# A change to a kernel

A Trainium2 kernel in raw Bass. Each change is traced through the code before it is run; then its result is given, and at the end why.

## The inputs

From the reference program:

~~~python
D_MODEL = 1024
BATCH = 1
SEQ = 1024
DEPTH = 1
DEC_BATCH = 8
DEC_SEQ = 1
PAST_LEN = 256
PAGE_SIZE = 128
N_HEADS = 8
HEAD_DIM = 64
V_DIM = 2 * HEAD_DIM
QK_WIDTH = N_HEADS * 2 * HEAD_DIM
ATTN_WIDTH = N_HEADS * V_DIM
ROPE_THETA = 10000.0
Q_BLOCK = 128
POOL_WINDOWS = (2, 4, 8, 16)
POOL_GROUPS = len(POOL_WINDOWS)
POOL_GROUP_DIM = 128
POOL_WIDTH = POOL_GROUPS * POOL_GROUP_DIM
POOL_OUT_DIM = D_MODEL // POOL_GROUPS
POOL_BUF = max(POOL_WINDOWS) - 1
N_BRANCHES = 2
IN_COLS = 2 * QK_WIDTH + ATTN_WIDTH + POOL_WIDTH + N_BRANCHES * D_MODEL
N_GROUPS = 4
EXPERTS_PER_GROUP = 4
N_EXPERTS = N_GROUPS * EXPERTS_PER_GROUP
TOP_K_IN_GROUP = 2
EXPERT_FF = D_MODEL // 4
LN_EPS = 1e-5
SUBLN_EPS = 1e-5
N_MOD = 6
kernel_name = "hybrid_pool_diffattn_hmoe_decode_step"
~~~

The reference program's inputs, by name, type and shape:

~~~text
x_prompt: float32 [1, 1024, 1024]
x_sample: float32 [8, 1, 1024]
cache_k: float32 [1, 20, 128, 8, 2, 64]
cache_v: float32 [1, 20, 128, 8, 128]
state_pool: float32 [1, 8, 15, 512]
page_table: int32 [8, 2]
c_prompt: float32 [1, 1024]
c_sample: float32 [8, 1024]
w_ada: float32 [1, 1024, 6144]
b_ada: float32 [1, 6144]
w_in: float32 [1, 1024, 5632]
lambda_q1: float32 [1, 64]
lambda_k1: float32 [1, 64]
lambda_q2: float32 [1, 64]
lambda_k2: float32 [1, 64]
subln_g: float32 [1, 128]
w_pool: float32 [1, 4, 128, 256]
pool_scale: float32 [1, 1024]
w_out: float32 [1, 1024, 1024]
ln1_g: float32 [1, 1024]
ln1_b: float32 [1, 1024]
w_group: float32 [1, 1024, 4]
b_group: float32 [1, 4]
w_router: float32 [1, 1024, 16]
b_router: float32 [1, 16]
w_e_gate: float32 [1, 16, 1024, 256]
w_e_up: float32 [1, 16, 1024, 256]
w_e_down: float32 [1, 16, 256, 1024]
ln2_g: float32 [1, 1024]
ln2_b: float32 [1, 1024]
~~~

## The kernel

This version passes the check below. Parts that the changes do not touch are left out, as marked.

~~~python
from contextlib import ExitStack
import numpy as np
import concourse.bass as bass
from concourse import mybir
F32 = mybir.dt.float32
F32R = mybir.dt.float32r
BF16 = mybir.dt.bfloat16
I32 = mybir.dt.int32
U32 = mybir.dt.uint32
ALU = mybir.AluOpType
ACT = mybir.ActivationFunctionType
AX = mybir.AxisListType
P = 128
D = 1024
KC = D // P
SEQ = 1024
NS = 8
T = SEQ + NS
PIECE = T // 3
NT = SEQ // P
H = 8
# ... lines 22 to 36 left out
SLOT_TILES = (2 * T + NE * (P - 1)) // P
# ... lines 38 to 43 left out
for _n, _w in (("ident", 128), ("mask", 128), ("tri", 128), ("half", 2), ("lane", 8), ("delta", 64), ("coef_a", 1), ("coef_b", 1),
               ("corr", 64), ("sel", 8), ("tok", 9), ("start", SLOT_TILES), ("valid", 9), ("dec", 4), ("eps", 1), ("ones", 128), ("row", 128)):
# ... lines 46 to 49 left out
def constants():
# ... lines 51 to 68 left out
    valid = np.ones((P, NT + 1))
# ... lines 70 to 72 left out
    put("eps", EPS)
    put("ones", 1.0)
# ... lines 75 to 81 left out
    def __init__(self, sem, per, first=0):
        self.sem, self.per, self.first = sem, per, first
    def wait(self, eng, h, k):
        eng.wait_ge(self.sem, h * self.per + (self.first + k + 1))
    def wait_first(self, eng, k):
        eng.wait_ge(self.sem, k + 1)
class Again:
    def __init__(self, sem, last):
        self.sem, self.last = sem, last
    def wait(self, eng, value):
        eng.wait_ge(self.sem, self.last + value)
class Chain:
    def __init__(self, eng, sem):
        self.eng, self.sem, self.base, self.n = eng, sem, 0, 0
# ... lines 96 to 118 left out
def _build(nc, ctx, I, O):
# ... lines 120 to 123 left out
    def dram(name, shape, dt=F32):
        return nc.dram_tensor(name, shape, dt, kind="Internal").ap()
# ... lines 126 to 145 left out
    def const(name):
        a, b = CONST_COLS[name]
        return cst[:, a:b]
    ident, ones = const("ident"), const("ones")
    S = ctx.enter_context(nc.psum_tensor("S", [P, 2048], F32))
    T0 = ctx.enter_context(nc.psum_tensor("T0", [P, 512], F32))
    AB = ctx.enter_context(nc.psum_tensor("AB", [P, 1024], F32))
    OB = ctx.enter_context(nc.psum_tensor("OB", [P, 512], F32))
    TB = [T0, AB[:, 0:512]]
    PB = AB[:, 512:1024]
    Sb = [S[:, 512 * i:512 * i + 512] for i in range(4)]
# ... lines 157 to 170 left out
    ks = smp.take(8)
    sE = smp.take(16, 8, 2)
    sT = smp.take(32, 2, 16)
    wsum = smp.take(16, 2, 8)
    dgw = smp.take(8)
    stat = smp.take(12, 2, 6)
    mv = smp.take(2)
    rstd1 = smp.take(1)
    pt = sb("pt", [1, 16], I32)
    mod_d = dram("mod_d", [9, NMOD * D])
# ... lines 181 to 186 stand in the diff
    x_p = I["x_prompt"].rearrange("b s d -> (b s) d")
    x_s = I["x_sample"].rearrange("b s d -> (b s) d")
    w_in = I["w_in"][0].rearrange("(k p) n -> p k n", p=P)
    w_ada = I["w_ada"][0].rearrange("(k p) n -> p k n", p=P)
    y_p = O[0].rearrange("b s d -> (b s) d")
    y_s = O[1].rearrange("b s d -> (b s) d")
    nk_p = O[2].rearrange("l b (t p) h m d -> (l b) p t h (m d)", p=P)
    nv_p = O[3].rearrange("l b (t p) h d -> (l b) p t h d", p=P)
    nk_s = O[5].rearrange("l b s h m d -> (l s) b h (m d)")
    nv_s = O[6].rearrange("l b s h d -> (l s) b h d")
# ... lines 197 to 207 left out
    cossin = f.take(2 * T, 2, T)
# ... lines 209 to 234 left out
    hT = [r.take(KC * T, KC, T) for _ in range(2)]
# ... lines 236 to 252 left out
    f.take(2 * T)
    ubuf = [f.take(16 + T) for _ in range(2)]
    sA = f.take(16 + SEQ)
    sB = f.take(16 + SEQ)
    pooled = f.take(T)
    poolo = [f.take(T) for _ in range(2)]
# ... lines 259 to 269 left out
    plr = [r1.take(T) for _ in range(2)]
# ... lines 271 to 288 left out
    f.take(2 * T)
# ... lines 290 to 292 left out
    gate0 = [f.take(PIECE) for _ in range(2)]
    gate1 = f.take(T)
    poolc = f.take(T)
    O32 = f.take(T)
    sqr = f.take(T)
# ... lines 298 to 300 left out
    q32, k32, v32 = f.take(T), f.take(T), f.take(T)
    assert f.at - 3 * T >= ada_one + KC * AW // 2 - KC * P
    swp = [f.take(PIECE) for _ in range(2)]
# ... lines 304 to 311 left out
    qb = sqr[:, 0:1024].rearrange("p (b f) -> p b f", b=8)
# ... lines 313 to 318 left out
    def ev(name, per, first=0):
        return Event(sem(name), per, first)
    s_ready, smax, exp_done, comb = ev("s_ready", 8), ev("smax", 8), ev("exp_done", 8), ev("comb", 8)
    t_ready, wt_hi, wt_lo, pv_done = ev("t_ready", 10), ev("wt_hi", 10), ev("wt_lo", 10), ev("pv_done", 10)
    o_copied = ev("o_copied", 4)
    kt_ready, kt_copied = ev("kt_ready", 5), ev("kt_copied", 5)
    qk_hi, qk_lo, v_hi, v_lo = ev("qk_hi", 1), ev("qk_lo", 1), ev("v_hi", 1), ev("v_lo", 1)
    sT_done, sT_ready = ev("sT_done", 1), ev("sT_ready", 1)
    q_st, qb_landed = sem("q_stored"), sem("q_everywhere")
    smx_done, sexp_done, pn_done = ev("smx_done", 1), ev("sexp_done", 1), ev("pn_done", 1)
# ... lines 329 to 335 stand in the diff
    poolc_landed = sem("poolc_landed")
    mg_st = sem("merged_stored")
    kout_st, vout_st, kvs_st = sem("kout_stored"), sem("vout_stored"), sem("kvs_stored")
    def at(a, n=D):
        return F[:, a:a + n]
    mt32 = [at(a).rearrange("p (k n) -> p k n", k=KC) for a in (0, 1024, 2064)]
    x3 = [at(3088), at(4112)]
    y3 = at(5136)
    x1t = [at(6160), at(17128)]
    g1b, l1g, l1b, sc2b, sh2b = at(7872), at(18160), at(16096), at(19192), at(20216)
# ... lines 346 to 358 left out
    lanes_ready, lanes_copied = Again(pnT_ready.sem, H), Again(w8_done.sem, H)
    assert f.at <= NF - 18 * SLOT_TILES - P
    r3 = Pool_(R, NR)
    wo = [r3.take(KC * D, KC, D) for _ in range(2)]
    r3.at = 2 * KC * T
    mhl = [[r3.take(D, KC, P) for _ in range(2)] for _ in range(3)]
    WB = [AB[:, :], S[:, 0:1024], S[:, 1024:2048]]
    off3 = resum[:, 0:1]
    TABLES = 13
    def at3(n):
        t = NT if n == 0 else n - 1
        return t, NS if n == 0 else P
# ... lines 371 to 377 stand in the diff
    m_hi, m_lo = sem("m_hi"), sem("m_lo")
    wout_ready, wout_used = sem("wout_ready"), sem("wout_used")
    var_done, std_done = sem("var_done"), sem("std_done")
    h2_done = sem("h2_done")
    x1_st, h2_st = [sem(f"x1_st{i}") for i in range(2)], [sem(f"h2_st{i}") for i in range(2)]
    h2T_ready, h2T_copied, rl_ready = sem("h2T_ready"), sem("h2T_copied"), sem("rl_ready")
    x1_ready = sem("x1_ready")
    w12 = sb("w12", [P, 18], F32)
    w1c, w2c = w12[:, 0:9], w12[:, 9:18]
    slot = [sb(f"slot{i}", [P, 9], U32) for i in range(2)]
# ... lines 388 to 456 left out
    x5_landed = [Again(ld_c, 48), Again(ld_x, 16 * 9), Again(ld_small, 16 * 8)]
    y5_landed = [Again(s_, 16 * (SLOT_TILES // 2)) for s_ in xg_landed] + [Again(sem(f"y5_landed{i}"), 0) for i in range(2, NT + 1)]
    out_st = Again(stT_ready, 1)
    tab5 = sem("tab5")
    mul5, sum5 = Again(h_full, 16), Again(ld_pool, 16)
    square_done, std5, mean_done, total_done = Again(h_hi, 17), Again(h_lo, 16), Again(xT_done, 16), Again(modT_copied, EARLY)
    out_ready, unit5 = Again(ada_done, NADA), Again(uT_copied, 8)
# ... lines 464 to 473 left out
    def kind(g):
        h, c = chunk_of(g // 3)
        return h, 3 * c + g % 3
    def step_pieces(h, i):
        first = 9 + 15 * h
        if h == H - 1:
            return [first + j for j in ((0,), (1,), (2,), (3,), (4, 5), (), (), ())[i]]
        return [first + j for j in ((0, 1), (2, 3), (4, 5), (6, 7), (8, 9), (10,), (11, 12), (13, 14))[i]]
    PBANK = (PB, TB[1])
    UBANK = (TB[1], TB[1], TB[1], Sb[0])
# ... lines 484 to 490 stand in the diff
        eng.wait_ge(w_hi.sem, U_CHUNKS + s + 1)
        eng.wait_ge(w_lo.sem, U_CHUNKS + s + 1)
    def raw_landed(s):
        return 16 * (U_CHUNKS // 2 + s // 2 + 1)
    def copied(eng, g):
        eng.wait_ge(piece_copied.sem, 3 * U_CHUNKS + g + 1)
    def ready(eng, g):
        eng.wait_ge(piece_ready.sem, 3 * U_CHUNKS + g + 1)
    def block_rows(h, i):
        return Wt[:, (8 * h + i) % 3, :]
# ... lines 501 to 508 left out
    def _(sp):
        with nc.allow_non_contiguous_dma(reason="small tables by feature"):
# ... lines 511 to 515 left out
            def ada(n):
# ... lines 517 to 522 left out
                sp.dma_start(badab[b][0:9, 0:AW], I["b_ada"][:, col:col + AW].to_broadcast([9, AW])).then_inc(ld_ada[b], 16)
# ... lines 524 to 536 left out
            for m, name in enumerate(("lambda_q1", "lambda_k1", "lambda_q2", "lambda_k2")):
                sp.dma_start(lamv[:, m, :], I[name].to_broadcast([P, 64])).then_inc(ld_small, 16)
# ... lines 539 to 573 left out
            def swap(g):
                h, n = kind(g)
                turn = 6 * h + n
                cols = slice((n % 3) * PIECE, (n % 3 + 1) * PIECE)
# ... lines 578 to 589 left out
                kt_copied.wait(sp, h, 1)
                sp.dma_start(nk_p[0, :, :, h:h + 1, :].rearrange("p t a d -> p t (a d)"), kout).then_inc(kout_st, 16)
                kt_copied.wait(sp, h, 4)
                sp.dma_start(nv_p[0, :, :, h:h + 1, :].rearrange("p t a d -> p t (a d)"), vt32).then_inc(vout_st, 16)
                sp.dma_start(nk_s[0, :, h:h + 1, :].rearrange("b a d -> b (a d)"), kso).then_inc(kvs_st, 16)
                sp.dma_start(nv_s[0, :, h:h + 1, :].rearrange("b a d -> b (a d)"), vso).then_inc(kvs_st, 16)
            def merged_stored(h):
                merged.wait(sp, h, 0)
                sp.dma_start(mg_d[h], poolc).then_inc(mg_st, 16)
            def queries_stored(h):
# ... lines 600 to 611 stand in the diff
                if k >= 5:
                    sp.wait_ge(wo_lo, k - 4)
                    sp.wait_ge(wo_hi, k - 4)
                sp.dma_start(wo32[b], wov[:, k, :]).then_inc(wo_landed[b].sem, 16)
            def columns3(n):
                b, (t, rows) = n % 3, at3(n)
                heads = 7 if n < 4 else 8
                if n >= 4:
                    sp.wait_ge(mg_st, 16 * H)
                if n >= 3:
# ... lines 622 to 631 left out
            def first_w_out():
# ... lines 633 to 639 left out
                table(brg[:, 0:4], I["b_group"].to_broadcast([P, 4]))
                table(brg[:, 4:20], I["b_router"].to_broadcast([P, 16]))
# ... lines 642 to 646 left out
            def first_columns():
                columns3(0)
                columns3(1)
                table(g1b, mod_d[0:1, 2 * D:3 * D].to_broadcast([P, D]))
            def last_tables():
# ... lines 652 to 654 left out
                table(l1b, I["ln1_b"].to_broadcast([P, D]))
# ... lines 656 to 662 left out
                for k, dst, src in ((5, l1g, I["ln1_g"]), (6, sc2b, mod_d[0:1, 4 * D:5 * D]), (7, sh2b, mod_d[0:1, 3 * D:4 * D])):
                    sp.wait_ge(wo_hi, k + 1)
                    sp.wait_ge(wo_lo, k + 1)
                    table(dst, src.to_broadcast([P, D]))
# ... lines 667 to 673 left out
            page_of = [sp.value_load(pt[0:1, n:n + 1], min_val=0, max_val=N_PHYS - 1) for n in range(16)]
            sp.wait_ge(ada_done, NADA)
            pages(0, ck, k_landed)
            sp.wait_ge(u_st, 16 * 8)
            for b in range(3):
                sp.wait_ge(ada_st[b], 16 * ABUF[EARLY:].count(b))
            queries_everywhere(0)
            for h in range(H):
                for i in range(8):
                    if i == 1:
# ... lines 684 to 689 stand in the diff
                        merged_stored(h - 1)
                    if i == 5:
                        if h < H - 1:
                            queries_everywhere(h + 1)
                        if h:
                            sp.wait_ge(mg_st, 16 * h)
                        else:
                            for b in range(2):
                                sp.wait_ge(pool_st[b], 16 * 4)
                        sp.dma_start(poolc, pool_d[h]).then_inc(poolc_landed, 16)
# ... lines 700 to 765 left out
            sp.dma_start(g2b, mod_d[0:1, 5 * D:6 * D].to_broadcast([P, D])).then_inc(tab5, 16)
            sp.dma_start(l2g, I["ln2_g"].to_broadcast([P, D])).then_inc(tab5, 16)
            sp.dma_start(l2b, I["ln2_b"].to_broadcast([P, D])).then_inc(tab5, 16)
# ... lines 769 to 786 left out
            for t in range(NT + 1):
                out_ready.wait(sp, t + 1)
                sp.dma_start(y_p[t * P:(t + 1) * P, :] if t < NT else y_s, ya[t][0:P if t < NT else NS, :]).then_inc(out_st.sem, 16)
                if t == 2:
                    sp.dma_start(x5[NT][0:NS, :], x1_d[SEQ:T, :]).then_inc(x5_landed[2].sem, 16)
# ... lines 792 to 794 left out
    def _(pe):
        mm, tr = nc.tensor.matmul, nc.tensor.transpose
        def mm3(out, w, m, start=True, stop=True):
            mm(out, w[0], m[1], start=start, stop=False)
            mm(out, w[1], m[0], start=False, stop=False)
            return mm(out, w[0], m[0], start=False, stop=stop)
        pe.wait_ge(ld_c, 48)
        pe.wait_ge(silu_done, 1)
        for k in range(KC):
            last = tr(TB[0][:, 9 * k:9 * k + 9], crow[0:9, k * P:(k + 1) * P], ident[0:9, 0:9])
        last.then_inc(cT_done, 1)
        pe.wait_ge(cT_copied, 1)
        def ada(n, bank):
            pe.wait_ge(ld_ada[ABUF[n]], 32 * ada_turn(n))
            for k in range(KC):
                for j in range(LANES):
                    last = mm(bank[32 * j:32 * j + 9, 0:LW], sTc[:, k, :], adaw[ABUF[n]][:, k, LW * j:LW * j + LW],
                              start=(k == 0), stop=(k == KC - 1), skip_group_check=True)
# ... lines 813 to 820 left out
        def x_columns(q):
            for m in range(4 * q, 4 * q + 4):
# ... lines 823 to 826 left out
                for t in range(4):
                    last = tr(TB[m % 2][:, t * P:(t + 1) * P], xr[:, 4 * (m % 2) + t, (m // 2) * P:(m // 2 + 1) * P], ident)
                last.then_inc(xT_done, 1)
        for n in range(EARLY):
            if n >= 4:
                pe.wait_ge(ada_row, n - 3)
            ada(n, Sb[n % 4])
# ... lines 834 to 843 left out
        def late(n):
# ... lines 845 to 847 left out
            bank = Sb[2 + n % 2]
            for k in range(KC):
                for j in range(LANES):
                    last = mm(bank[32 * j:32 * j + 9, 0:LW], sTc[:, k, :], adaw[ABUF[n]][:, k, LW * j:LW * j + LW],
                              start=(k == 0), stop=(k == KC - 1), skip_group_check=True)
# ... lines 853 to 856 left out
        def piece(b, s, bank, low):
            x = [t[:, :, s * PIECE:(s + 1) * PIECE] for t in hT]
            for k in range(KC):
                mm(bank[:, 0:PIECE], whl[b][0][:, k, :], x[1][:, k, :], start=(k == 0), stop=False)
                mm(bank[:, 0:PIECE], whl[b][0][:, k, :], x[0][:, k, :], start=False, stop=False)
            low()
            for k in range(KC):
                last = mm(bank[:, 0:PIECE], whl[b][1][:, k, :], x[0][:, k, :], start=False, stop=(k == KC - 1))
            return last
        def state_columns():
            pe.wait_ge(ld_pool, 16)
            for g in range(4):
                last = tr(TB[0][:, 120 * g:120 * g + 120], stt[0:120, g * P:(g + 1) * P], ident[0:120, 0:120])
            last.then_inc(stT_ready, 1)
        def turn_u(g):
# ... lines 872 to 875 left out
            tr(UBANK[g][0:NS, P:2 * P], ubuf[g % 2][:, 16 + SEQ:16 + T], ident).then_inc(uT_ready, 1)
        def pooling(g):
            pe.wait_ge(pool_split, 2 * (g + 1))
            pe.wait_ge(pl_hi, 2 * (g + 1))
            for c in range(2):
                for s in range(3):
# ... lines 882 to 884 left out
                    mm3(POOLBANK[n][:, 0:PIECE], [w[:, c * P:(c + 1) * P] for w in wpr],
                        [x[:, s * PIECE:(s + 1) * PIECE] for x in plr]).then_inc(pool_ready, 1)
        for g in range(4):
            w_hi.wait_first(pe, g)
            for s in range(3):
# ... lines 890 to 892 left out
                piece(g % 2, s, Sb[n % 2], lambda: w_lo.wait_first(pe, g)).then_inc(piece_ready.sem, 1)
# ... lines 894 to 913 left out
        def kv_rows(h, n):
# ... lines 915 to 919 left out
            bank = Sb[1 + 2 * (n % 2)]
# ... lines 921 to 924 left out
            else:
                tr(bank[0:NS, 0:P], k32[:, SEQ:T], ident)
                last = tr(bank[0:NS, P:2 * P], v32[:, SEQ:T], ident)
            last.then_inc(kt_ready.sem, 1)
        def scores(h, i):
            if i:
                exp_done.wait(pe, h, i - 1)
            else:
                qk_hi.wait(pe, h, 0)
                qk_lo.wait(pe, h, 0)
# ... lines 935 to 941 stand in the diff
                for x, y in ((0, 1), (1, 0), (0, 0)):
                    for m in range(2):
                        half = slice(HD * m, HD * m + HD)
                        mm(S[:, m * SEQ + a:m * SEQ + a + n], qhl[x][half, i * P:(i + 1) * P], khl[y][half, a:a + n],
                           start=(x == 0 and y == 1), stop=(x == 0 and y == 0), skip_group_check=True)
            for m in range(2):
                last = mm(S[:, m * SEQ + i * P:m * SEQ + L], identb[:, :], maskb[:, :], start=False, stop=True, skip_group_check=True)
            last.then_inc(s_ready.sem, 1)
        def turn(h, n):
            p, g = group(n)
# ... lines 952 to 958 stand in the diff
            elif n == 3:
                sexp_done.wait(pe, h, 0)
            elif n == 5:
                w8_done.wait(pe, h, 0)
            elif n == 6:
                osT_copied.wait(pe, h, 0)
            else:
                wt_lo.wait(pe, h, n - 1)
            below = ((0, 0), (0, 1), (1, 1)) if g == p else ((0, 0), (0, 1), (1, 0), (1, 1))
            for place, (j, t) in enumerate(below):
                last = tr(TB[0][:, place * P:(place + 1) * P],
                          block_rows(h, 2 * p + t)[:, (2 * g + j) * P:(2 * g + j + 1) * P], ident)
            last.then_inc(t_ready.sem, 1)
        def product(h, n):
            p, g = group(n)
            if n == 0:
                v_lo.wait(pe, h, 0)
                if h:
                    o_copied.wait(pe, h - 1, 3)
            elif g == 0:
                o_copied.wait(pe, h, p - 1)
            wt_lo.wait(pe, h, n)
            for j in range(2):
                skip = P if g == p and j == 1 else 0
                last = mm3(OB[:, skip:256], [v[:, 2 * g + j, :] for v in vhl], [w[:, 256 * j:256 * j + 256 - skip] for w in wt[n % 2]],
                           start=(g == 0 and j == 0), stop=(g == p and j == 1))
            last.then_inc(pv_done.sem, 1)
        def squares(h):
# ... lines 987 to 999 stand in the diff
            for j in range(2):
                tr(TB[0][0:16, j * P:(j + 1) * P], sT[:, j, :], ident)
            mm(TB[0][0:16, PAST:PAST + 1], sE[:, :, :], ones[:, 0:1], start=True, stop=True).then_inc(sT_ready.sem, 1)
        def page_columns(h):
            pn_done.wait(pe, h, 0)
            wt_lo.wait(pe, h, 4)
            for j in range(2):
                tr(TB[0][:, j * 16:j * 16 + 16], ps32[0:16, j * P:(j + 1) * P], ident[0:16, 0:16])
            mm(TB[0][0:NS, 32:33], const("sel")[0:16, :], ps32[0:16, PAST:PAST + 1], start=True, stop=True).then_inc(pnT_ready.sem, 1)
        def page_values(h):
            w8_done.wait(pe, h, 0)
            wt_lo.wait(pe, h, 5)
            pe.wait_ge(v_landed, (h + 1) * 256)
            mm(TB[0][0:NS, 0:P], dgw[0:NS, :], vso, start=True, stop=False, skip_group_check=True)
            for r in range(4):
                for j in range(4):
                    last = mm(TB[0][32 * j:32 * j + NS, 0:P], W8[:, 4 * r + j, :], KV[:, 4 * r + j, :],
                              start=(r == 0 and j > 0), stop=(r == 3), skip_group_check=True)
            last.then_inc(os_ready.sem, 1)
        def sample_columns(h):
            os_copied.wait(pe, h, 0)
            mm(TB[0][:, 0:NS], os32, const("lane"), start=True, stop=True).then_inc(osT_ready.sem, 1)
        def unit(n, k, halves=(0, 1)):
            rows = at3(n)[1]
            if k == 0:
# ... lines 1025 to 1029 left out
                else:
                    exp_done.wait(pe, H - 1, 7)
                if n == 2 and 0 in halves:
                    ln_done.wait(pe, H - 1, 0)
            if k == KC - 1:
                mb_hi.wait(pe, n + 1)
                mb_lo.wait(pe, n + 1)
# ... lines 1037 to 1050 left out
        for h in range(H):
            for i in range(8):
# ... lines 1053 to 1055 left out
                def filler():
                    if todo:
                        todo.pop(0)()
                scores(h, i)
                if i == 0:
                    filler()
# ... lines 1062 to 1068 left out
                    filler()
# ... lines 1070 to 1077 left out
                        product(h - 1, 7)
                if i == 1:
                    if h:
                        turn(h - 1, 8)
                    filler()
                    if h:
                        product(h - 1, 8)
                        turn(h - 1, 9)
                    filler()
                    if h:
                        product(h - 1, 9)
# ... lines 1089 to 1097 stand in the diff
                    filler()
                if i == 4:
                    turn(h, 1)
                    filler()
                    product(h, 1)
                    turn(h, 2)
                    filler()
                    product(h, 2)
                if i == 5:
                    page_rows(h)
                    filler()
                if i == 6:
                    turn(h, 3)
                    filler()
                    product(h, 3)
                    turn(h, 4)
                    filler()
                    product(h, 4)
                    page_columns(h)
                if i == 7:
                    turn(h, 5)
                    filler()
                    product(h, 5)
                    page_values(h)
                    filler()
# ... lines 1123 to 1141 left out
        def project(n, q, ks):
# ... lines 1143 to 1147 left out
            if n == 3 and ks[-1] == KC - 1:
                mb_hi.wait(pe, 4)
                mb_lo.wait(pe, 4)
# ... lines 1151 to 1164 left out
        def router(n):
# ... lines 1166 to 1169 left out
            for r in range(2):
                for j in range(4):
                    last = mm(lane_bank[n % 2][32 * j:32 * j + 32, 0:rows], wrg_wide[4 * r + j], h2T[:, 4 * r + j, 0:rows],
                              start=(r == 0), stop=(r == 1), skip_group_check=True)
            last.then_inc(lanes_ready.sem, 1)
        def logits(n):
            t, rows = at3(n)
            lanes_copied.wait(pe, n + 1)
            mm(OB[0:rows, 20 * t:20 * t + 20], lane_sum[n % 2][:, 0:rows], lane_sel, start=True, stop=True, skip_group_check=True).then_inc(rl_ready, 1)
# ... lines 1179 to 1197 left out
        turn_rows3(8, 1, Sb[0])
# ... lines 1199 to 1202 left out
        mm(TB[1][:, 0:160], onesb[:, :], Mb[:, :], start=True, stop=True)
        mm(T0[:, 0:160], trib[:, :], Mb[:, :], start=True, stop=True).then_inc(pos_ready, 1)
        for c in range(2):
            pe.wait_ge(onehots, c + 1)
            for t in range(NT + 1):
                n, rows = 9 * c + t, P if t < NT else NS
                last = mm(OB[:, 0:SLOT_TILES], row_hot[0:rows, n, :], tile_tok[0:rows, n, :], start=(n == 0), stop=(n == 17))
        last.then_inc(idx_ready, 1)
        stage_end(pe, 1)
        def turn_rows(n, b, landed, later):
# ... lines 1213 to 1215 left out
            for k in range(KC):
                last = tr(TB[k // 4][:, (k % 4) * P:(k % 4 + 1) * P], xg[b][:, k * P:(k + 1) * P], ident)
# ... lines 1218 to 1220 left out
        def gate_up(n, b, later):
# ... lines 1222 to 1225 left out
            for q in range(2):
# ... lines 1227 to 1229 left out
                for k in range(4 * q, 4 * q + 4):
                    last = mm3(Sb[b], [x[:, k, :] for x in hg[b]], [w[:, k, :] for w in gu[b]], start=(k == 0), stop=(k == KC - 1))
# ... lines 1232 to 1239 left out
        def down(n, b, later):
# ... lines 1241 to 1246 left out
            for q in range(2):
                for c in range(2):
                    last = mm3(Sb[2 + q], [a[:, c, :] for a in aT], [w[:, c, 512 * q:512 * q + 512] for w in dn[b]],
                               start=(c == 0), stop=(c == 1))
            last.then_inc(dn_used, 1)
        def tile4(n, b, landed, before, more=True):
# ... lines 1253 to 1260 left out
        for c in range(2):
            for t in range(NT + 1):
                n, rows = 9 * c + t, P if t < NT else NS
                last = mm(PB[:, 0:SLOT_TILES], row_hot[0:rows, n, :].bitcast(F32), tile_w[0:rows, n, :], start=(n == 0), stop=(n == 17))
# ... lines 1265 to 1277 left out
        for t in range(NT + 1):
# ... lines 1279 to 1283 left out
            for q in range(2):
                cols = slice(512 * q, 512 * q + 512)
                mm(bank[0:rows, cols], aident[0:rows, 0:rows], x5[t][0:rows, cols], start=True, stop=False)
            mul5.wait(pe, t + 1)
            for q in range(2):
                cols = slice(512 * q, 512 * q + 512)
                last = mm(bank[0:rows, cols], ident[0:rows, 0:rows], ya[t][0:rows, cols], start=False, stop=True)
            last.then_inc(sum5.sem, 1)
    @block.scalar
    def _(act):
# ... lines 1294 to 1297 left out
        def act_(out, in_, func=ACT.Copy, **kw):
            return nc.scalar.activation(out, in_, func, **kw)
# ... lines 1300 to 1309 left out
        for m in range(16):
            h_hi_part(m)
            if m == 11:
                act.wait_ge(lam_sum, 1)
                act_(lamt[:, 0:2], lamt[:, 2:4], ACT.Exp).then_inc(lam_exp, 1)
                w_split(0)
        act.wait_ge(hs_ready, 1)
        act_(hT[0][:, :, SEQ:T], hs32).then_inc(h_hi, 1)
# ... lines 1318 to 1335 left out
        def pool_rows(g):
            for c in range(2):
# ... lines 1338 to 1340 left out
                for s in range(3):
                    n = 3 * ch + s
                    act.wait_ge(pool_ready, n + 1)
                    act_(poolo[c][:, s * PIECE:(s + 1) * PIECE], POOLBANK[n][:, 0:PIECE], ACT.Copy, scale=pscale[:, ch:ch + 1])\
# ... lines 1345 to 1347 left out
        def late(n):
# ... lines 1349 to 1351 left out
            for j in range(LANES):
                last = act_(modrow[ABUF[n]][0:9, LW * j:LW * j + LW], Sb[2 + n % 2][32 * j:32 * j + 9, 0:LW])
            last.then_inc(late_copied, 1)
        def split(s):
            act.wait_ge(w_landed[s % 2], raw_landed(s))
            if s >= 2:
                ready(act, 3 * (s - 2) + 2)
            act_(whl[s % 2][0], wraw2[s % 2]).then_inc(w_hi.sem, 1)
        def take(g):
            h, n = kind(g)
            cols = slice((n % 3) * PIECE, (n % 3 + 1) * PIECE)
# ... lines 1363 to 1369 stand in the diff
                if h < H - 1:
                    merged.wait(act, h - 1, 0)
                else:
                    kt_ready.wait(act, h, 4)
            ready(act, g)
            bank = PBANK[g % 2][:, 0:PIECE]
            if n < 9:
                act_((q32, k32, v32)[n // 3][:, cols], bank).then_inc(piece_copied.sem, 1)
            elif n < 12:
                turn = 3 * h + n - 9
# ... lines 1380 to 1386 left out
                act_(gate0[turn % 2] if h < H - 1 else q32[:, cols], bank, ACT.Tanh, scale=0.5).then_inc(piece_copied.sem, 1)
            else:
                act_((gate1 if h < H - 1 else k32)[:, cols], bank, ACT.Tanh, scale=0.5).then_inc(piece_copied.sem, 1)
            if g % 3 == 2 and g // 3 + 2 < N_CHUNKS and g != 8:
                split(g // 3 + 2)
        def rows(h, n):
# ... lines 1393 to 1402 left out
            bank = Sb[1 + 2 * (n % 2)]
# ... lines 1404 to 1408 left out
        def operands_qk(h):
# ... lines 1410 to 1412 left out
            act_(qhl[0], q32[:, 0:SEQ], ACT.Copy, scale=SCALE)
            act_(khl[0], k32[:, 0:SEQ]).then_inc(qk_hi.sem, 1)
        def operands_v(h):
# ... lines 1416 to 1418 left out
            act_(vhl[0], vt32).then_inc(v_hi.sem, 1)
        def exps(h, i):
# ... lines 1421 to 1424 left out
            act_(Pr[:, 0, 0:L], S[:, 0:L], ACT.Exp, bias=nmax[:, 0:1], accum_out=esum[:, 0:1])
            act_(Pr[:, 1, 0:L], S[:, SEQ:SEQ + L], ACT.Exp, bias=nmax[:, 1:2], accum_out=esum[:, 1:2]).then_inc(exp_done.sem, 1)
        def weights(h, n):
# ... lines 1428 to 1430 left out
            act_(wt[n % 2][0][:, 0:turned(n)], TB[0][:, 0:turned(n)]).then_inc(wt_hi.sem, 1)
        def outputs(h, p):
            pv_done.wait(act, h, (p + 1) * (p + 2) // 2 - 1)
            if p == 0 and h:
                merged.wait(act, h - 1, 0)
            act_(O32[:, 256 * p:256 * p + 256], OB[:, 0:256]).then_inc(o_copied.sem, 1)
        def squares(h):
            o_copied.wait(act, h, 3)
            osT_copied.wait(act, h, 0)
            if h < H - 1:
# ... lines 1441 to 1449 stand in the diff
            smx_done.wait(act, h, 0)
            act_(ps32[0:16, 0:PAST + 1], TB[0][0:16, 0:PAST + 1], ACT.Exp, scale=SCALE, bias=snm[0:16, :], accum_out=sss[0:16, :]).then_inc(sexp_done.sem, 1)
        def sample_rows(h):
            os_ready.wait(act, h, 0)
            for j in range(4):
                last = act_(os32[32 * j:32 * j + NS, :], TB[0][32 * j:32 * j + NS, 0:P])
            last.then_inc(os_copied.sem, 1)
        def sample_columns(h):
            osT_ready.wait(act, h, 0)
            act_(O32[:, SEQ:T], TB[0][:, 0:NS]).then_inc(osT_copied.sem, 1)
# ... lines 1460 to 1471 left out
        def last_hi(n):
            t, rows = at3(n)
            act_(mhl[n % 3][0][:, 7, 0:rows], poolc[:, t * P:t * P + rows]).then_inc(mb_hi.sem, 1)
# ... lines 1475 to 1477 left out
        for g in range(4):
# ... lines 1479 to 1483 left out
            for s in range(3):
                n = 3 * g + s
                piece_ready.wait_first(act, n)
                act_(ubuf[g % 2][:, 16 + s * PIECE:16 + (s + 1) * PIECE], Sb[n % 2][:, 0:PIECE]).then_inc(piece_copied.sem, 1)
# ... lines 1488 to 1508 left out
        for h in range(H):
            for i in range(8):
                todo = step_pieces(h, i)
                def filler():
                    if todo:
                        take(todo.pop(0))
                if i == 0:
# ... lines 1516 to 1518 left out
                    filler()
# ... lines 1520 to 1523 left out
                    filler()
                    for n in range(2, 5):
                        rows(h, n)
                if i == 1:
                    if h:
                        weights(h - 1, 8)
                    exps(h, i)
                    filler()
                    if h:
                        weights(h - 1, 9)
                    filler()
                if i == 2:
                    if h:
                        outputs(h - 1, 3)
                        squares(h - 1)
                    exps(h, i)
# ... lines 1540 to 1550 stand in the diff
                    outputs(h, 0)
                    weights(h, 1)
                    exps(h, i)
                    filler()
                    weights(h, 2)
                    filler()
                    if h == H - 1:
                        w_out_hi(0)
                if i == 5:
                    outputs(h, 1)
                    exps(h, i)
                    page_exps(h)
                    filler()
# ... lines 1564 to 1567 left out
                if i == 6:
                    weights(h, 3)
                    exps(h, i)
                    filler()
                    weights(h, 4)
                    filler()
# ... lines 1574 to 1577 left out
                if i == 7:
# ... lines 1579 to 1582 left out
                    filler()
                    outputs(h, 2)
                    sample_rows(h)
                    filler()
# ... lines 1587 to 1596 left out
        inverse_rms(H - 1)
# ... lines 1598 to 1607 left out
        def deviation(n):
            rows = at3(n)[1]
            act.wait_ge(var_done, n + 1)
            act_(rstd1[0:rows, :], mv[0:rows, 1:2], ACT.Sqrt, bias=const("eps")[0:rows, :]).then_inc(std_done, 1)
        def normal(n):
# ... lines 1613 to 1616 left out
            act_(x1t[n % 2][0:rows, :], y3[0:rows, :], ACT.Identity, scale=rstd1[0:rows, :], bias=off3[0:rows, :]).then_inc(norm3_done.sem, 1)
# ... lines 1618 to 1701 left out
        columns(8, 1, Sb[0])
# ... lines 1703 to 1705 left out
        act_(rt36[0], rt36[1], ACT.Exp).then_inc(route_exp_done, 1)
        act.wait_ge(route_exp, 2)
        act_(r9[2], r9[3], ACT.Exp).then_inc(route_exp_done, 1)
# ... lines 1709 to 1716 left out
        def silu4(n, b, later):
# ... lines 1718 to 1720 left out
            act_(silu, Sb[b][:, 0:FF], ACT.Silu).then_inc(silu_ok, 1)
        def rows_out(n, b, i, st):
# ... lines 1723 to 1725 left out
            act_(yv[b], S[:, 1024:2048], ACT.Copy, scale=wslot[:, bass.ds(i + b * HALF, 1)] if not isinstance(i, int) else wslot[:, i + b * HALF:i + b * HALF + 1]).then_inc(y_copied, 1)
# ... lines 1727 to 1733 left out
        def rows_hi(n, b):
            for q in range(2):
                act.wait_ge(xgT_ready, n * 2 + (q + 1))
                act_(hg[b][0][:, 4 * q:4 * q + 4, :], TB[q][:, :].rearrange("p (a b) -> p a b", a=4)).then_inc(hg_hi, 1)
# ... lines 1738 to 1743 left out
        def tile4(n, b, i, before, more=True):
# ... lines 1745 to 1776 left out
        def squared(t):
            rows = P if t < NT else NS
            mean_done.wait(act, t + 1)
            act_(WB[t % 3][0:rows, :], WB[t % 3][0:rows, :], ACT.Square, bias=nmean5[t % 3][0:rows, :], accum_out=square5[t % 3][0:rows, :]).then_inc(square_done.sem, 1)
            square_done.wait(act, t + 1)
            act_(rstd5[t % 3][0:rows, :], square5[t % 3][0:rows, :], ACT.Sqrt, scale=1.0 / D, bias=const("eps")[0:rows, :]).then_inc(std5.sem, 1)
        act_(rstd5[0], const("eps"), ACT.Sqrt)
# ... lines 1784 to 1789 left out
    def _(dve):
# ... lines 1791 to 1803 left out
        V(nc.vector.tensor_copy(maskb[:, :], const("mask")))
        V(nc.vector.tensor_copy(identb[:, :], ident))
        V(nc.vector.tensor_copy(trib[:, :], const("tri")))
        V(nc.vector.tensor_copy(onesb[:, :], ones))
        dve.wait_ge(cT_done, 1)
        nc.vector.tensor_copy(sTc, TB[0][:, 0:72].rearrange("p (a b) -> p a b", a=8)).then_inc(cT_copied, 1)
        def h_part(m):
# ... lines 1811 to 1813 left out
            mark(TS(h32[m % 2], TB[m % 2][:, :], modT[:, 8 + m // 2, 0:1], modT[:, m // 2, 0:1], ALU.mult, ALU.add), h_full, m + 1)
# ... lines 1815 to 1825 left out
        for n in range(EARLY):
            ada_sum(n, Sb[n % 4])
# ... lines 1828 to 1845 left out
        V(TT(coef, const("coef_b"), neglam, ALU.mult))
        V(TT(coef, coef, const("coef_a"), ALU.add))
# ... lines 1848 to 1850 left out
        V(TT(hT[1][:, :, SEQ:T], hs32, hT[0][:, :, SEQ:T].bitcast(F32), ALU.subtract))
# ... lines 1852 to 1857 left out
        mark(nc.vector.tensor_copy(stall, TB[0][:, 0:480].rearrange("p (g n) -> p g n", g=4)), stT_copied, 1)
        def pooled_rows(g, win):
# ... lines 1860 to 1866 left out
            V(TT(cur[:, 16:32], cur[:, 16:32], const("corr")[:, 16 * g:16 * g + 16], ALU.mult))
            V(STT(out=pooled[:, 0:SEQ], in0=cur[:, 16:16 + SEQ], scalar=1.0 / win, in1=ub[:, 16:16 + SEQ], op0=ALU.mult, op1=ALU.subtract))
            V(rsum(ssum, stall[:, g, :].rearrange("p (b r) -> p b r", b=NS)[:, :, 16 - win:BUF]))
            us = ub[:, 16 + SEQ:16 + T]
            V(TT(ssum, ssum, us, ALU.add))
            mark(STT(out=pooled[:, SEQ:T], in0=ssum, scalar=1.0 / win, in1=us, op0=ALU.mult, op1=ALU.subtract), pooled_done, g + 1)
# ... lines 1873 to 1878 left out
        def rope(g):
            h, n = kind(g)
            turn = 6 * h + n
            cols = slice((n % 3) * PIECE, (n % 3 + 1) * PIECE)
# ... lines 1883 to 1887 left out
        def operands_qk(h):
            piece_rope.wait(dve, h, 5)
            V(nc.vector.tensor_copy(qs, q32[:, SEQ:T]))
            V(nc.vector.tensor_copy(ks, k32[:, SEQ:T]))
# ... lines 1892 to 1894 left out
        def operands_v(h):
            v_hi.wait(dve, h, 0)
# ... lines 1897 to 1905 left out
        def combine(h, i):
            L = (i + 1) * P
            exp_done.wait(dve, h, i)
# ... lines 1909 to 1915 left out
            w = rows[:, 0:L]
            V(TS(w, Pr[:, 0, 0:L], resum[:, 0:1], None, ALU.mult))
            STT(out=w, in0=Pr[:, 1, 0:L], scalar=resum[:, 1:2], in1=w, op0=ALU.mult, op1=ALU.add).then_inc(comb.sem, 1)
        def weights(h, n):
            wt_hi.wait(dve, h, n)
            cols = slice(0, turned(n))
            TT(wt[n % 2][1][:, cols], TB[0][:, cols], wt[n % 2][0][:, cols].bitcast(F32), ALU.subtract).then_inc(wt_lo.sem, 1)
        def page_products(h):
            if h == 0:
                dve.wait_ge(u_st, 16 * 8)
# ... lines 1926 to 1932 stand in the diff
                row = qb[:, 4 * q:4 * q + 4, :].rearrange("p b (o f) -> p b o f", o=1).to_broadcast([P, 4, 2, P])
                TT(kv, kv, row, ALU.mult).then_inc(qbc_used.sem, 1)
        def page_scores(h):
            qbc_used.wait(dve, h, 1)
            for j in range(PAGES):
                V(rsum(sT[:, j, :].rearrange("p (b m) -> p b m", m=2),
                       KV.rearrange("p (b j) (m d) -> p b j m d", j=2, m=2)[:, :, j]))
            V(TT(qs, qs, ks, ALU.mult))
            TT(sE, qs.rearrange("p (b o) -> p b o", o=1).to_broadcast([P, 8, 2]),
               const("half").rearrange("p (o m) -> p o m", o=1).to_broadcast([P, 8, 2]), ALU.mult).then_inc(sT_done.sem, 1)
        def page_max(h):
            sT_ready.wait(dve, h, 0)
            V(rmax(snm[0:16, :], TB[0][0:16, 0:PAST + 1]))
# ... lines 1946 to 1951 left out
        def page_columns(h):
            pnT_ready.wait(dve, h, 0)
            V(rsum(wsum.rearrange("p j b -> p (j b)"), TB[0][:, 0:32].rearrange("p (n m) -> p n m", m=2)))
            V(TT(W8.rearrange("p (b j) c -> p b j c", j=2),
                 const("delta").rearrange("p (b o c) -> p b o c", b=8, o=1).to_broadcast([P, 8, 2, 8]),
                 wsum.rearrange("p j (b o) -> p b j o", o=1).to_broadcast([P, 8, 2, 8]), ALU.mult))
            TS(dgw[0:NS, :], ident[0:NS, 0:NS], TB[0][0:NS, 32:33], None, ALU.mult).then_inc(w8_done.sem, 1)
        def pool_gate(h, k):
            turn = 3 * h + k
            copied(dve, 9 + 15 * h + (k if h == H - 1 else 9 + k))
            if k == 0:
                dve.wait_ge(poolc_landed, (h + 1) * 16)
            cols = slice(k * PIECE, (k + 1) * PIECE)
            STT(out=poolc[:, cols], in0=gate0[turn % 2] if h < H - 1 else q32[:, cols], scalar=1.0, in1=poolc[:, cols], op0=ALU.add, op1=ALU.mult).then_inc(gate0_used.sem, 1)
        def merge(h):
            copied(dve, 9 + 15 * h + (5 if h == H - 1 else 14))
            osT_copied.wait(dve, h, 0)
            sq_done.wait(dve, h, 0)
# ... lines 1970 to 1976 stand in the diff
        def tables3():
            chunk_split(dve, N_CHUNKS - 1)
            V(nc.vector.memset(rlv, 0.0))
            V(nc.vector.memset(Mb[:, :], 0.0))
            V(nc.vector.memset(segs, 1.0))
            V(nc.vector.memset(segs.rearrange("p (e j) -> p e j", e=16)[:, :, 0:1], 0.0))
            dve.wait_ge(tab_landed, 16 * TABLES)
            V(TT(lane_sel, ident[:, 0:20], ident[:, 32:52], ALU.add))
            for j in range(2, 4):
                V(TT(lane_sel, lane_sel, ident[:, 32 * j:32 * j + 20], ALU.add))
# ... lines 1987 to 1996 left out
        def last_lo(n):
            t, rows = at3(n)
            mb_hi.wait(dve, n + 1)
            TT(mhl[n % 3][1][:, 7, 0:rows], poolc[:, t * P:t * P + rows], mhl[n % 3][0][:, 7, 0:rows].bitcast(F32), ALU.subtract).then_inc(mb_lo.sem, 1)
# ... lines 2001 to 2152 left out
        V(TT(rlv[:, 0:NT, :], OB[:, 0:20 * NT].rearrange("p (t n) -> p t n", t=NT),
             brg.rearrange("p (o n) -> p o n", o=1).to_broadcast([P, NT, 20]), ALU.add))
        V(TT(rlv[0:NS, NT, :], OB[0:NS, 20 * NT:20 * NT + 20], brg[0:NS, :], ALU.add))
        def bc(a, n):
            return a.rearrange("p (t o) -> p t o", o=1).to_broadcast([P, 9, n])
        dec = const("dec").rearrange("p (o n) -> p o n", o=1).to_broadcast([P, 9, 4])
# ... lines 2159 to 2167 left out
        hg44 = oh_g.rearrange("p t (g o) -> p t g o", o=1).to_broadcast([P, 9, 4, 4])
# ... lines 2169 to 2176 left out
        for M, oh in ((M14, oh1), (M24, oh2)):
            V(TT(M, hg44, oh.rearrange("p t (o e) -> p t o e", o=1).to_broadcast([P, 9, 4, 4]), ALU.mult))
        V(TT(M12, M1, M2, ALU.add))
        mark(TT(Mb[:, :].rearrange("p (e j) -> p j e", e=16)[:, 1:10, :], M12, bc(const("valid"), 16), ALU.mult), m_mask, 1)
# ... lines 2181 to 2183 left out
        V(scan(pref, segs, TB[1][:, 0:160], 0.0, ALU.mult, ALU.add))
# ... lines 2185 to 2190 left out
        V(TT(slotf, slotf, base[:, 0:16].rearrange("p (o e) -> p o e", o=1).to_broadcast([P, 9, 16]), ALU.add))
# ... lines 2192 to 2200 left out
        tokens = const("tok").rearrange("p (t o) -> p t o", o=1).to_broadcast([P, 9, SLOT_TILES])
        V(TT(tile_hot, const("start").rearrange("p (o j) -> p o j", o=1).to_broadcast([P, 18, SLOT_TILES]),
             slot_b.to_broadcast([P, 18, SLOT_TILES]), ALU.is_equal))
        for c in range(2):
            half = slice(9 * c, 9 * c + 9)
            V(TT(row_hot[:, half, :], row_ids.rearrange("p (o r) -> p o r", o=1).to_broadcast([P, 9, P]),
                 slot_r[:, half, :].to_broadcast([P, 9, P]), ALU.is_equal))
# ... lines 2208 to 2214 left out
        TT(tile_w, tile_hot.bitcast(F32), w12[:, :].rearrange("p (n o) -> p n o", o=1).to_broadcast([P, 18, SLOT_TILES]), ALU.mult).then_inc(ws_ready, 1)
# ... lines 2216 to 2219 left out
        V(TT(tef, base[:, 1:17].rearrange("p (o e) -> p o e", o=1).to_broadcast([P, 32, 16]),
             const("start").rearrange("p (j o) -> p j o", o=1).to_broadcast([P, 32, 16]), ALU.is_le))
# ... lines 2222 to 2231 left out
        def gated(n, b, later):
# ... lines 2233 to 2235 left out
            TT(av, silu, Sb[b][:, FF:2 * FF], ALU.mult).then_inc(av_done, 1)
# ... lines 2237 to 2239 left out
        def rows_lo(n, b):
            for q in range(2):
                dve.wait_ge(hg_hi, n * 2 + (q + 1))
                TT(hg[b][1][:, 4 * q:4 * q + 4, :], TB[q][:, :].rearrange("p (a b) -> p a b", a=4),
# ... lines 2244 to 2248 left out
        def tile4(n, b, before, more=True):
# ... lines 2250 to 2396 left out
~~~

## The check

Each version is built for the chip and then run in the instruction-level simulator with its race detector on. The run must end, and the outputs must be finite and agree with the reference within bounds. A version can fail by a data race, a semaphore race, a deadlock, NaN or inf, wrong values, a read of memory that it has not written, or a refusal by the build. The simulator fills memory that was never written with NaN and refuses most reads of bytes that still belong to an earlier tile.

## Change 1, to the kernel above

~~~diff
--- before.py
+++ after.py
@@ -181,6 +181,7 @@
     pool_d = dram("pool_d", [8, P, T])
     mg_d = dram("mg_d", [8, P, T])
     q_d = dram("q_d", [H, NS * P])
+    rms_d = dram("rms_d", [H, T])
     x1_d = dram("x1_d", [T, D])
     h2_d = dram("h2_d", [T, D])
     y_d = dram("y_d", [SLOTS, D])
@@ -329,7 +330,7 @@
     qbc_used = ev("qbc_used", 2)
     pnT_ready, w8_done, os_ready, os_copied = ev("pnT_ready", 1), ev("w8_done", 1), ev("os_ready", 1), ev("os_copied", 1)
     osT_ready, osT_copied = ev("osT_ready", 1), ev("osT_copied", 1)
-    sq_done, ms_ready, ln_done, rst_done = ev("sq_done", 1), ev("ms_ready", 3), ev("ln_done", 3), ev("rst_done", 1)
+    sq_done, ms_ready, ln_done, rst_done = ev("sq_done", 1), ev("ms_ready", 1), ev("ln_done", 1), ev("rst_done", 1)
     gate0_used = ev("gate0_used", 3)
     merged = ev("merged", 1)
     k_landed, v_landed = sem("kpages_landed"), sem("vpages_landed")
@@ -371,7 +372,7 @@
     wo_landed = [Again(ld_ada[i], 32 * ABUF.count(i)) for i in range(3)] + [Again(swap_landed[i], 64 * 3 * H) for i in range(2)]
     x3_landed, X3 = pool_st, 16 * 4
     off3_done, norm3_done = Again(comb.sem, 8 * H), Again(wt_hi.sem, 10 * H)
-    mb_hi, mb_lo = Again(v_hi.sem, H), Again(qb_landed, 16 * H)
+    mb_hi, mb_lo = Again(v_hi.sem, H), Again(qb_landed, 16 * (2 * H - 1))
     wo_hi, wo_lo = sem("wo_hi"), sem("wo_lo")
     tab_landed = sem("tab_landed")
     m_landed = [Again(sem(f"m_landed{i}"), 0) for i in range(2)] + [Again(state_st, 16)]
@@ -484,7 +485,7 @@
     POOLBANK = [(TB[0], OB, PB)[n % 3] for n in range(18)] + [(TB[0], OB)[n % 2] for n in range(18, 24)]
     def late_after(n):
         return [EARLY + 2 + n + (n > 5) + (n > 8) + e for e in range(2 if n in (5, 8) else 1)]
-    SQBANK = (Sb[1], Sb[3], TB[0])
+    QUARTER = T // 4
     SQLAST = (Sb[2], OB, TB[0])
     LAST = 9 + 15 * (H - 1)
     def chunk_split(eng, s):
@@ -600,12 +601,17 @@
                 piece_rope.wait(sp, h, 2)
                 sp.dma_start(q_d[h].rearrange("(b f) -> f b", b=NS), q32[:, SEQ:T]).then_inc(q_st, 16)
             def queries_everywhere(h):
-                sp.wait_ge(q_st, 16 * (h + 1))
+                sp.wait_ge(q_st, 16 * max(2 * h, 1))
                 if h >= 1:
                     qbc_used.wait(sp, h - 1, 1)
                 if h >= 2:
                     merged.wait(sp, h - 2, 0)
                 sp.dma_start(sqr[:, 0:1024], q_d[h:h + 1].to_broadcast([P, NS * P])).then_inc(qb_landed, 16)
+            def rms_everywhere(h):
+                rst_done.wait(sp, h, 0)
+                sp.dma_start(rms_d[h].rearrange("(q n) -> q n", q=4), sqr[0:P:32, 0:QUARTER]).then_inc(q_st, 16)
+                sp.wait_ge(q_st, 16 * (2 * h + 3))
+                sp.dma_start(sqr, rms_d[h:h + 1].to_broadcast([P, T])).then_inc(qb_landed, 16)
             wov = I["w_out"][0].rearrange("(k p) n -> p k n", p=P)
             def w_out_chunk(k):
                 b = k % 5
@@ -684,6 +690,8 @@
                         rows_stored(h)
                         if h == H - 1:
                             first_w_out()
+                    if i == 3 and h:
+                        rms_everywhere(h - 1)
                     if i == 3 and h < H - 1:
                         queries_stored(h + 1)
                     if i == 4 and h:
@@ -935,7 +943,7 @@
                 if h:
                     exp_done.wait(pe, h - 1, 7)
             if i == 4 and h:
-                ln_done.wait(pe, h - 1, 1)
+                ln_done.wait(pe, h - 1, 0)
             L = (i + 1) * P
             for a in range(0, L, 512):
                 n = min(512, L - a)
@@ -952,7 +960,7 @@
             if g == 0:
                 comb.wait(pe, h, 2 * p + 1)
             if n == 1 and h:
-                ln_done.wait(pe, h - 1, 2)
+                ln_done.wait(pe, h - 1, 0)
             if n == 0:
                 if h:
                     wt_lo.wait(pe, h - 1, 9)
@@ -987,13 +995,16 @@
             sq_done.wait(pe, h, 0)
             if h < H - 1:
                 kt_copied.wait(pe, h + 1, 4)
-                wt_lo.wait(pe, h + 1, 0)
-            else:
-                wt_lo.wait(pe, h, 9)
-                o_copied.wait(pe, h, 3)
-                exp_done.wait(pe, h, 7)
+                for q in range(4):
+                    last = mm(Sb[1][32 * q:32 * q + 32, 0:QUARTER], ones[:, 0:32], sqr[:, q * QUARTER:(q + 1) * QUARTER],
+                              start=True, stop=True, skip_group_check=True)
+                last.then_inc(ms_ready.sem, 1)
+                return
+            wt_lo.wait(pe, h, 9)
+            o_copied.wait(pe, h, 3)
+            exp_done.wait(pe, h, 7)
             for c in range(3):
-                mm((SQBANK if h < H - 1 else SQLAST)[c][:, 0:PIECE], ones, sqr[:, c * PIECE:(c + 1) * PIECE], start=True, stop=True).then_inc(ms_ready.sem, 1)
+                mm(SQLAST[c][:, 0:PIECE], ones, sqr[:, c * PIECE:(c + 1) * PIECE], start=True, stop=True).then_inc(ms_ready.sem, 1)
         def page_rows(h):
             sT_done.wait(pe, h, 0)
             wt_lo.wait(pe, h, 2)
@@ -1089,9 +1100,9 @@
                 if i == 2:
                     turn(h, 0)
                     filler()
-                    filler()
                     if h:
                         squares(h - 1)
+                    filler()
                 if i == 3:
                     filler()
                     product(h, 0)
@@ -1363,7 +1374,7 @@
             if n in (0, 3) and h:
                 qk_lo.wait(act, h - 1, 0)
             if n == 2 and h:
-                act.wait_ge(q_st, 16 * h)
+                act.wait_ge(q_st, 16 * max(2 * h - 2, 1))
             if n in (3, 6) and h:
                 kt_ready.wait(act, h - 1, 4)
             if n == 12 and h:
@@ -1441,9 +1452,15 @@
                 qbc_used.wait(act, h + 1, 1)
             act_(sqr, O32, ACT.Square).then_inc(sq_done.sem, 1)
         def inverse_rms(h):
+            if h < H - 1:
+                ms_ready.wait(act, h, 0)
+                act_(sqr[:, 0:QUARTER], Sb[1][:, 0:QUARTER], ACT.Ln, scale=1.0 / P, bias=const("eps")).then_inc(ln_done.sem, 1)
+                ln_done.wait(act, h, 0)
+                act_(sqr[:, 0:QUARTER], sqr[:, 0:QUARTER], ACT.Exp, scale=-0.5).then_inc(rst_done.sem, 1)
+                return
             for c in range(3):
                 ms_ready.wait(act, h, c)
-                act_(sqr[:, c * PIECE:(c + 1) * PIECE], (SQBANK if h < H - 1 else SQLAST)[c][:, 0:PIECE], ACT.Ln, scale=1.0 / P, bias=const("eps")).then_inc(ln_done.sem, 1)
+                act_(sqr[:, c * PIECE:(c + 1) * PIECE], SQLAST[c][:, 0:PIECE], ACT.Ln, scale=1.0 / P, bias=const("eps")).then_inc(ln_done.sem, 1)
             ln_done.wait(act, h, 2)
             act_(sqr, sqr, ACT.Exp, scale=-0.5).then_inc(rst_done.sem, 1)
         def page_exps(h):
@@ -1540,11 +1557,11 @@
                     weights(h, 0)
                     filler()
                     operands_v(h)
+                    if h:
+                        inverse_rms(h - 1)
                     filler()
                 if i == 3:
                     exps(h, i)
-                    if h:
-                        inverse_rms(h - 1)
                     filler()
                     filler()
                 if i == 4:
@@ -1926,7 +1943,7 @@
                 for b in range(3):
                     dve.wait_ge(ada_st[b], 16 * ABUF[EARLY:].count(b))
                 V(nc.vector.memset(os32, 0.0))
-            dve.wait_ge(qb_landed, (h + 1) * 16)
+            dve.wait_ge(qb_landed, 16 * max(2 * h, 1))
             dve.wait_ge(k_landed, (h + 1) * 256)
             for q in range(2):
                 kv = KV[:, 8 * q:8 * q + 8, :].rearrange("p (b j) f -> p b j f", j=2)
@@ -1970,7 +1987,10 @@
             V(STT(out=O32, in0=gate1 if h < H - 1 else k32, scalar=1.0, in1=O32, op0=ALU.add, op1=ALU.mult))
             if h == H - 1:
                 tables3()
-            rst_done.wait(dve, h, 0)
+            if h < H - 1:
+                dve.wait_ge(qb_landed, 16 * (2 * h + 3))
+            else:
+                rst_done.wait(dve, h, 0)
             V(STT(out=O32, in0=sqr, scalar=sublng, in1=O32, op0=ALU.mult, op1=ALU.mult))
             gate0_used.wait(dve, h, 2)
             TT(poolc, poolc, O32, ALU.add).then_inc(merged.sem, 1)
~~~

### Trace

1. The hunks in order.
   - New DRAM `rms_d [8, 1032]`.
   - `ms_ready` and `ln_done` go from 3 per head to 1.
   - The base of `mb_lo` on `qb_landed` becomes 16*15 = 240.
   - `SQBANK` goes and `QUARTER` = 258 comes.
   - `queries_everywhere` gets a new `q_st` threshold, and `rms_everywhere` is new: a store from `sqr`, then a broadcast into `sqr`.
   - SP calls it at i = 3.
   - The PE `ln_done` waits at scores i = 4 and turn n = 1 take index 0.
   - `squares` puts four quadrant matmuls in `Sb[1]` and loses `wt_lo(h+1,0)`.
   - PE calls `squares` one filler earlier.
   - The ACT `q_st` threshold changes.
   - `inverse_rms` gets a short form and moves to i = 2.
   - The DVE `qb_landed` threshold changes in `page_products`, and `merge` gets a `qb_landed` wait in place of `rst_done` for every head but the last.

2. `q_st` run by hand.
   - q0 makes 16. Loop 0, i = 3 stores q1: 32. Loop 1, i = 3 runs rms0 (48), then q2 (64). Loop 2: rms1 (80), q3 (96). Loop 6: rms5, q7 (224). Loop 7: rms6 (240).
   - `queries_everywhere(h)` wants 16, 32, 64, 96 ... 224, and each is the total just after q_h.
   - `rms_everywhere(h)` wants 16*(2h+3): 48 for h = 0, 240 for h = 6, and both equal the total after its own store.
   - Could a later DMA fill a count early? The Trainium skill's DMA page warns of two DMAs in flight on one semaphore. q1 is waited in `queries_everywhere(1)` (32) before rms0 is issued. rms0 is waited (48) before q2, and q2 (64) before rms1. At most one is in flight, so no count can be met by the wrong pair.

3. The ACT wait at n = 2, `16 * max(2 * h - 2, 1)`, guards `q32[:, SEQ:T]` of the previous head. Head 1 wants 16 (q0), head 2 wants 32 (q1), head 3 wants 64 (q2), head 7 wants 192 (8 stores would be 128; the order q0..q6 plus rms0..rms4 gives 12*16 = 192). The store of q0 is issued before the loops and the others at i = 3 of an earlier loop, while the take comes at i = 1 of the next. Met and sufficient.

4. `qb_landed`: qe0 16, qe1 32, rms0 48, qe2 64, rms1 80 ... qe7 at loop 6 gives 8 + 6 = 14, so 224, and rms6 gives 240.
   - `page_products` wants 16, 32, 64 ... 224: right.
   - `merge(h)` wants 48 ... 240: right.
   - Overlap: rms0 is issued after `rst_done(0)`, which follows Square(0), which follows `qbc_used.wait(act, h + 1, 1)`, so qe1 had landed. qe2 waits `merged(0)`, which follows 48. Serial again.
   - `mb_lo` starts at 240, and `last_lo` is on DVE after `merge(6)`, which waited 240.

5. Event arithmetic with `per` = 1. Heads 0..6 give 7 increments of each. Head 7: `ms_ready.wait(act, 7, c)` wants 8, 9, 10, and three matmuls give them. `ln_done.wait(act, 7, 2)` wants 10. `ln_done.wait(pe, H - 1, 0)` wants 8, the Ln of `Sb[2]`, as in the old meaning 22. Does an unprinted line rest on the old totals of 24? Those lines are left out; the printed `Again` uses do not name these semaphores.

6. The `Sb[1]` bank. At loop h, i = 2, `scores` with L = 384 touches columns 0..383 and 1024..1407, that is `Sb[0]` and `Sb[2]`; i = 3 stays there with L = 512. `kv_rows` n = 0, 2, 4 use `Sb[1]`, and `kt_copied.wait(pe, h + 1, 4)` remains. The next writer is `scores` i = 4 (L = 640), behind `ln_done.wait(pe, h - 1, 0)`, which fires after the single Ln over all of `Sb[1]`. No two engines meet in the bank.

7. The matmul form. The stationary operand `ones[:, 0:32]` is 128 x 32, the moving one is 128 x 258, and the output starts at partition 0, 32, 64 or 96 with 32 rows. Do four `start=True` clear each other? The PSUM page makes the zero region bank × written quadrant, and each matmul owns one; nothing accumulates. All 128 partitions × 258 columns get written before the Ln reads them, and 258*4 = 1032 is T. Only the last increments, and matmuls complete in program order by the Trainium skill's page on TensorE. The column-tiled shape matches the passing `ada` form.

8. The removed `wt_lo.wait(pe, h + 1, 0)`. It guarded `TB[0]` when third piece c = 2 went there; that write is gone. Next on `TB[0]` is turn(h,1): its n falls to the `else`, `wt_lo.wait(pe, h, 0)`. `product(h, 0)` waits the same value before that. Closed.

9. `sqr` accesses in order.
   - Square, then four matmul reads, then `ms_ready`.
   - Ln writes columns 0..257, having waited for the last read. Exp is in place behind `ln_done.wait(act, h, 0)`, so the same-engine read is guarded.
   - `rst_done`, then the store DMA reads rows 0, 32, 64, 96. Row 32q holds the values of tokens 258q..258q+257, and `(q n) -> q n` puts them at 258q. Values are right.
   - The partition step lies in dim 0 of the DMA pattern, as the DMA rules ask.
   - The `q_st` wait orders the DRAM read after the DRAM write and the overwrite of `sqr` after its read. The matmul reads are ordered before it through `ms_ready` and `rst_done`.
   - `merge` reads `sqr` after landing; qe(h+2) waits `merged(h)`. Columns 1024..1031 are covered by the 1032-wide broadcast.

10. Could the moved calls lock? ACT at i = 2: outputs, squares, exps, weights(h,0), filler, operands_v, inverse_rms, filler. PE: scores, turn(h,0), filler, squares, filler.
    - ACT's first take needs PE's first filler, before `squares`.
    - PE `squares` needs `sq_done` (ACT, earlier in i = 2) and `kt_copied` (i = 0).
    - `inverse_rms` needs only those matmuls.
    - PE's second piece does not feed anything ACT waits for earlier.

11. SP at i = 3 blocks on `rst_done(h-1)`. ACT reaches it needing `page_products(h)`, fed by qe(h) from loop h-1, i = 5, and PE's first i = 2 piece, none issued by SP after i = 3. `merged_stored(h-1)` is at i = 4, after the broadcast that `merge` needs. A swap of loop h's i = 2 pieces needs ACT's second filler, which follows `inverse_rms` without an SP dependency. Where DVE calls `merge`, and where SP calls `swap` and what it waits for, is left out. The old `merge` already had to follow ACT's exps at i = 3, so on DVE it stands late enough as far as can be read. `first_w_out` at loop 7, i = 1 precedes rms6; its waits are left out.

12. Weighing. All counts come out exact at first, middle and last head, the bank and buffer reuses are guarded, and the layout of the quarters is consistent. The riskiest new access is the broadcast into `sqr`, closed by `sp.wait_ge(q_st, 16 * (2 * h + 3))` before it and the `qb_landed` wait in `merge` after it. What remains is a cycle through unprinted SP or DVE lines, or an unprinted user of the shrunken event totals. The forecast is a pass.

Verdict before the run: it passes the check (chance of passing: 82 in 100).

### Result

The version passed the check. It also gave the right result on a Trainium2 chip.

## Why change 1 passed

A near version deadlocked:

~~~text
DeadlockException: Deadlock detected!
simulate(): machine quiescent with 52 timeline(s) still parked — deadlock:
  core 0 I-10498: parked on SemWait { wait: SyncWait { sync_type: semaphore, id: 170, ant_name: Some("q_stored"), wait_mode: sem_ge_imm, wait_value: Some(32), wait_reg: None }, receive_overhead_ns: 4 }
  core 0 I-12591: parked on SemWait { wait: SyncWait { sync_type: semaphore, id: 131, ant_name: Some("w_hi"), wait_mode: sem_ge_imm, wait_value: Some(10), wait_reg: None }, receive_overhead_ns: 7 }
[cut]
~~~

From that version to this one:

~~~diff
--- before.py
+++ after.py
@@ -1375,5 +1375,5 @@
                 qk_lo.wait(act, h - 1, 0)
             if n == 2 and h:
-                act.wait_ge(q_st, 32 * h)
+                act.wait_ge(q_st, 16 * max(2 * h - 2, 1))
             if n in (3, 6) and h:
                 kt_ready.wait(act, h - 1, 4)
~~~

The place that could most easily break is the ACT wait before piece n = 2 of head h overwrites `q32[:, SEQ:T]`. That piece is taken in loop h-1 at i = 1. By then SP can have issued only q0 to q(h-1) and, for h of 2 or more, rms0 to rms(h-3). That makes 1 store for h = 1 and h + (h-2) = 2h-2 stores after that. `act.wait_ge(q_st, 16 * max(2 * h - 2, 1))` asks for exactly that total: 16, 32, 64, up to 192. It therefore covers the store of the old queries and nothing later.

The near version asked `32 * h`. For head 1 that is 32, which needs q1. The store of q1 waits `piece_rope.wait(sp, h, 2)`, and so needs the very piece that ACT was about to copy.

The message fits. I-10498 is parked on `q_stored` at 32, likely ACT at g = 11. After g = 11, ACT would call `split(5)`, whose `w_hi` value is 4 + 5 + 1 = 10, where I-12591 is parked.

The rule comes from the code: on a shared counter, a wait may ask only for increments that do not depend on work which the waiter does after that wait.

The trace in hindsight. Step 3 decided it: its thresholds of 16, 32, 64 and 192 recount correctly, and it places the take at i = 1, after stores made before the loops or at i = 3 of an earlier loop. Step 2's serial order of the `q_st` stores also holds. 

Step 11 rests partly on left-out lines (where DVE calls `merge`, the waits inside `swap` and `first_w_out`), and step 5 leaves unseen users of the old event totals open. The pass settles both doubts for the simulator, and the chip run gave right results too.

To carry over. When a new DMA stream joins an existing semaphore, recount each wait on it from the stores already issued at that loop position. Check that none of the counted stores needs work that the waiting engine has yet to do.
